# A change to a kernel

A Trainium2 kernel in Tile for eight cores. Each change is traced through the code before it is run; then its result is given, and at the end why.

## The inputs

From the reference program:

~~~python
D_MODEL = 1024
BATCH = 1
SEQ = 256
DEPTH = 2
D_MIX = D_MODEL
GLA_HEADS = 4
GLA_DV = D_MIX // 2 // GLA_HEADS
GLA_DK = GLA_DV // 2
GLA_RANK = 16
GLA_GATE_NORM = 16.0
HG_HEADS = 4
HG_DK = 128
HG_DV = D_MIX // 2 // HG_HEADS
CHUNK = 64
D_FF_DENSE = 2816
N_EXPERTS = 8
TOP_K = 2
D_FF_EXPERT = 3584
PLE_DIM = 256
EPS = 1e-6
HEAD_EPS = 1e-5
F_MIN = 1e-6
GLA_QK = GLA_HEADS * GLA_DK
GLA_V = GLA_HEADS * GLA_DV
HG_K = HG_HEADS * HG_DK
HG_V = HG_HEADS * HG_DV
IN_SPLIT_SIZES = (GLA_QK, GLA_QK, GLA_V, GLA_V, GLA_RANK, GLA_RANK,
                  HG_K, HG_K, HG_K, HG_V, HG_V)
D_IN_PROJ = sum(IN_SPLIT_SIZES)
kernel_name = "hybrid_gla_hgrn2_moe_bidir_encoder"
_drawn_inputs = setup_float32
def setup_float32(seed: int = 0) -> dict:
    key = jax.random.key(0)
    ks = jax.random.split(key, 24)
    f32 = jnp.float32
    def nrm(k, shape, fan_in):
        return jax.random.normal(k, shape, f32) * (fan_in ** -0.5)
    def gain(k, shape):
        return 1.0 + 0.05 * jax.random.normal(k, shape, f32)
    n_dense = (DEPTH + 1) // 2
    n_moe = DEPTH // 2
    return {
        "x": jax.random.normal(ks[0], (BATCH, SEQ, D_MODEL), f32),
        "p": jax.random.normal(ks[1], (DEPTH, BATCH, SEQ, PLE_DIM), f32),
        "w_in": nrm(ks[2], (DEPTH, D_MODEL, D_IN_PROJ), D_MODEL),
        "gla_wg2": nrm(ks[3], (DEPTH, 2, GLA_RANK, GLA_QK), GLA_RANK),
        "gla_bg": 0.1 * jax.random.normal(ks[4], (DEPTH, 2, GLA_QK), f32),
        "hg_lb_logits": jax.random.normal(ks[5], (DEPTH, 2, HG_K), f32),
        "gla_onorm": gain(ks[6], (DEPTH, GLA_DV)),
        "hg_onorm": gain(ks[7], (DEPTH, HG_DV)),
        "w_out": nrm(ks[8], (DEPTH, D_MIX, D_MODEL), D_MIX),
        "norm_mix": gain(ks[9], (DEPTH, D_MODEL)),
        "norm_ffn": gain(ks[10], (DEPTH, D_MODEL)),
        "w_dense_gate": nrm(ks[11], (n_dense, D_MODEL, D_FF_DENSE), D_MODEL),
        "w_dense_up": nrm(ks[12], (n_dense, D_MODEL, D_FF_DENSE), D_MODEL),
        "w_dense_down": nrm(ks[13], (n_dense, D_FF_DENSE, D_MODEL), D_FF_DENSE),
        "w_router": nrm(ks[14], (n_moe, D_MODEL, N_EXPERTS), D_MODEL),
        "w_exp_gate": nrm(ks[15], (n_moe, N_EXPERTS, D_MODEL, D_FF_EXPERT), D_MODEL),
        "w_exp_up": nrm(ks[16], (n_moe, N_EXPERTS, D_MODEL, D_FF_EXPERT), D_MODEL),
        "w_exp_down": nrm(ks[17], (n_moe, N_EXPERTS, D_FF_EXPERT, D_MODEL), D_FF_EXPERT),
        "w_ple_proj": nrm(ks[18], (DEPTH, PLE_DIM, D_MODEL), PLE_DIM),
        "w_ple_gate": nrm(ks[19], (DEPTH, D_MODEL, D_MODEL), D_MODEL),
        "norm_ple": gain(ks[20], (DEPTH, D_MODEL)),
        "norm_final": gain(ks[21], (D_MODEL,)),
    }
def setup_float32(seed=0):
    import zlib
    import numpy as np
    out = dict(_drawn_inputs(seed))
    spreads = {}
    factors = {}
    for name, (base, spread) in spreads.items():
        noise = np.random.default_rng([zlib.crc32(name.encode()), seed]).standard_normal(out[name].shape)
        drawn = base * np.exp(spread * noise) if base else spread * noise
        out[name] = __import__('jax').numpy.asarray(drawn.astype(out[name].dtype))
    for name, factor in factors.items():
        out[name] = (out[name] * factor).astype(out[name].dtype)
    return out
def setup_inputs():
    return {k: jnp.asarray(v).astype(jnp.bfloat16) for k, v in setup_float32(0).items()}
~~~

## The kernel

This version passes the check below. Parts that the changes do not touch are left out, as marked.

~~~python
import numpy as np
import concourse.bass as bass
from concourse import mybir
BF = mybir.dt.bfloat16
F32 = mybir.dt.float32
AF = mybir.ActivationFunctionType
ALU = mybir.AluOpType
EX = ("core_a", "core_b", "hbm")
GROUPS = [list(range(8))]
D = 1024
HALVES = (64, 32, 16, 8, 4)
def input_shard_spec():
    return {
        "w_dense_gate": (None, None, EX),
        "w_dense_up": (None, None, EX),
        "w_dense_down": (None, EX, None),
        "w_exp_gate": (None, EX, None, None),
        "w_exp_up": (None, EX, None, None),
        "w_exp_down": (None, EX, None, None),
    }
def _decay_consts():
    T = 256
    s = np.arange(T)[:, None]
    t = np.arange(T)[None, :]
    def level(h):
        a = (t // (2 * h)) * 2 * h
        up = t >= a + h
        return np.where(up, (s >= a + h) & (s <= t), (s > t) & (s <= a + h - 1)).astype(np.float32)
    def pair(h):
        return ((s // (2 * h) == t // (2 * h)) & (s % (2 * h) < h) & (t % (2 * h) >= h)).astype(np.float32)
    r = (t // 4) * 4 + 1
    diag = ((s > r) & (s <= t)).astype(np.float32) - ((s > t) & (s <= r)).astype(np.float32)
    lv = [level(h) for h in HALVES]
    m = [pair(h) for h in HALVES] + [((s // 4 == t // 4) & (s <= t)).astype(np.float32)]
    cross = level(128)
    out = []
    for d in range(2):
        f = (lambda a: a) if d == 0 else (lambda a: a[::-1, ::-1])
        lo = lambda a: f(a)[:128, :128]
        hi = lambda a: f(a)[128:, 128:]
        cols = [hi(cross), lo(-diag), lo(cross)] + [lo(a) for a in lv] + [lo(diag)]
        cols += [lo(a) for a in m]
        on = np.ones((128, 128), np.float32)
        on[:, 0] = d == 0
        on[:, 1] = d == 1
        cols += [on]
        out.append(np.concatenate(cols, axis=1))
    return np.stack(out)
def kernel(tc, ins, outs):
    import ml_dtypes
    nc = tc.nc
    out = outs[0]
    bf = ml_dtypes.bfloat16
    NPL = 16
    CAP = 88
    dcon = nc.inline_tensor(_decay_consts().astype(bf), name="decay_consts")
    eye = nc.inline_tensor(np.eye(128, dtype=np.float32).astype(bf), name="eye_const")
    tric = nc.inline_tensor(np.triu(np.ones((128, 128), np.float32), 1).astype(bf), name="tri_const")
    selc = nc.inline_tensor(np.repeat(np.eye(8, dtype=np.float32)[:, None, :], 128, axis=1).copy(), name="sel_const")
    pid = nc.sync.partition_id()
    head = pid // 2
    dirn = pid % 2
    with (
        tc.sbuf_pool(name="keep", bufs=1) as keep,
        tc.sbuf_pool(name="wts", bufs=1) as wp,
        tc.sbuf_pool(name="exps", bufs=4) as ep,
        tc.sbuf_pool(name="work", bufs=1) as wk,
        tc.sbuf_pool(name="work2", bufs=1) as wk2,
        tc.psum_pool(name="ps", bufs=1) as pp,
    ):
        nc.scalar.preload_act_table_set("natural_log_exp_and_others")
        jobs = []
        def dma(out, in_):
            jobs.append((out, in_))
        def cost(ap):
            n = 1
            for d in ap.shape:
                n *= d
            return n * 2 / 330e3 * (2 if ap.shape[-1] * 2 < 512 else 1)
        def issue(budget=1e9, after=None):
            while jobs and budget > 0.4:
                o, a = jobs.pop(0)
                budget -= cost(o)
                d = nc.sync.dma_start(out=o, in_=a)
                if after is not None:
                    tc.add_manual_dep(
                        d.ins, after.ins.name, mybir.DependencyInfo(mybir.DependencyClass.Sync, mybir.DependencyReason.DATA), reason="loads beside the exchange"
                    )
                    after = None
        sdma = nc.scalar.dma_start
        def yone():
            return pp.tile([128, 512], F32, name="y", tag="y", bufs=2)
        def one():
            return pp.tile([128, 512], F32, name="b", tag="b", bufs=6)
        recv_a = [keep.tile([128, 8, 2, 32], BF, name=f"recv_a{l}") for l in range(2)]
        recv_b = [keep.tile([128, 8, 32], BF, name=f"recv_b{l}") for l in range(2)]
        recv_v = keep.tile([128, 8, 8, 32], BF, name="recv_v")
        recv_p = [keep.tile([128, 8, 4, 32], BF, name=f"recv_p{h}") for h in range(2)]
        recv_u = keep.tile([128, 8, 8, 32], BF, name="recv_u")
        recv_f = recv_u[:].rearrange("p k r t -> p k (r t)")
        xt = wk2.tile([128, 2, 1024], BF, name="xt", tag="sm0")
        nc.sync.dma_start(out=xt[:, 0, :], in_=ins["x"][0, 0:128, :])
        sdma(out=xt[:, 1, :], in_=ins["x"][0, 128:256, :])
        def load_win(l):
            w = wp.tile([128, 8, 784], BF, name="win", tag="win")
            src = ins["w_in"][l].rearrange("(k p) c -> p k c", p=128)
            segs = [
                (0, 16, 1536 + dirn * 16),
                (144, 128, 2080 + head * 128 + dirn * 512),
                (16, 64, 256 + head * 64),
                (80, 64, head * 64),
                (272, 128, 1568 + head * 128),
                (656, 128, 1024 + head * 128 + dirn * 2592),
                (400, 128, 512 + head * 128),
                (528, 128, 3104 + head * 128),
            ]
            g2 = wp.tile([128, 64], BF, name="wg2", tag="wg2")
            for i, (o, n, c) in enumerate(segs):
                dma(out=w[:, :, o : o + n], in_=src[:, :, bass.ds(c, n)])
                if i == 1:
                    dma(out=g2[0:16, :], in_=ins["gla_wg2"][l, bass.ds(dirn, 1), :, bass.ds(head * 64, 64)].rearrange("o r c -> (o r) c"))
                    dma(out=g2[16:17, :], in_=ins["gla_bg"][l, bass.ds(dirn, 1), bass.ds(head * 64, 64)])
            return w, g2
        def load_square(name, l, tag):
            w = wp.tile([128, 8, 1024], BF, name=tag, tag=tag)
            src = ins[name][l].rearrange("(k p) c -> p k c", p=128)
            for i in range(8):
                dma(out=w[:, i, :], in_=src[:, i, :])
            return w
        def load_ple(l):
            pj = wp.tile([128, 2, 1024], BF, name="wplp", tag="wplp")
            dma(out=pj[:], in_=ins["w_ple_proj"][l].rearrange("(k p) c -> p k c", p=128))
            return load_square("w_ple_gate", l, "wple"), pj
        idn = keep.tile([128, 128], BF, name="idn")
        sdma(out=idn[:], in_=eye[:, :])
        rows = keep.tile([128, 128], BF, name="rows")
        wide = keep.tile([128, 512], BF, name="wide")
        nc.vector.memset(wide[:], 1.0)
        nc.vector.memset(rows[:], 0.0)
        sdma(out=rows[0:16, :], in_=ins["norm_mix"][:, :].rearrange("l (k c) -> (l k) c", c=128))
        win0 = load_win(0)
        dc = keep.tile([128, NPL, 128], BF, name="dc")
        jobs.insert(7, (dc[:], dcon[bass.ds(dirn, 1)].rearrange("o s (a t) -> (o s) a t", t=128)))
        issue()
        rdma = nc.gpsimd.dma_start
        r0 = 16
        for nm in ("norm_ffn", "norm_ple"):
            rdma(out=rows[r0 : r0 + 16, :], in_=ins[nm][:, :].rearrange("l (k c) -> (l k) c", c=128))
            r0 += 16
        rdma(out=rows[48:56, :], in_=ins["norm_final"][:].rearrange("(k c) -> k c", c=128))
        rdma(out=rows[56:58, :], in_=ins["gla_onorm"][:, :])
        rdma(out=rows[58:60, :], in_=ins["hg_onorm"][:, :])
        xown = wk.tile([32, 1024], BF, name="xown", tag="hid")
        dma(out=xown[:], in_=ins["x"][0, bass.ds(pid * 32, 32), :])
        pown = wk.tile([32, 2, 256], BF, name="pown", tag="st")
        dma(out=pown[:], in_=ins["p"][:, 0, bass.ds(pid * 32, 32), :].rearrange("l t c -> t l c"))
        lbrows = keep.tile([1, 2, 128], BF, name="lbrows")
        lbcols = keep.tile([2, 128], BF, name="lbcols")
        lsrc = ins["hg_lb_logits"][:, bass.ds(dirn, 1), bass.ds(head * 128, 128)]
        dma(out=lbcols[:], in_=lsrc.rearrange("l o c -> (l o) c"))
        dma(out=lbrows[:], in_=lsrc.rearrange("l o c -> o l c"))
        sel = keep.tile([128, 8], F32, name="sel")
        dma(out=sel[:], in_=selc[bass.ds(pid, 1)].rearrange("o p e -> (o p) e"))
        wr = keep.tile([128, 8, 8], BF, name="wr")
        dma(out=wr[:], in_=ins["w_router"][0].rearrange("(k p) e -> p k e", p=128))
        tri = keep.tile([128, 128], BF, name="tri")
        dma(out=tri[:], in_=tric[:, :])
        iot = keep.tile([128, 256], F32, name="iot")
        nc.gpsimd.iota(iot[:], [[1, 256]], base=0, channel_multiplier=0, allow_small_or_imprecise_dtypes=True)
        small = jobs[:]
        del jobs[:]
        wout0 = load_square("w_out", 0, "wout")
        for i, job in enumerate(small):
            jobs.insert(2 * i + 1, job)
        wdg = wp.tile([128, 8, 352], BF, name="wdg")
        dma(out=wdg[:], in_=ins["w_dense_gate"][0].rearrange("(k p) f -> p k f", p=128))
        wdu = wp.tile([128, 8, 352], BF, name="wdu")
        dma(out=wdu[:], in_=ins["w_dense_up"][0].rearrange("(k p) f -> p k f", p=128))
        wdd = wp.tile([128, 3, 1024], BF, name="wdd")
        dma(out=wdd[:, 0:2, :], in_=ins["w_dense_down"][0, 0:256, :].rearrange("(k p) c -> p k c", p=128))
        dma(out=wdd[0:96, 2, :], in_=ins["w_dense_down"][0, 256:352, :])
        last = jobs[-2:]
        del jobs[-2:]
        issue()
        jobs.extend(last)
        ones = keep.tile([128, 128], BF, name="ones")
        nc.vector.memset(ones[:], 1.0)
        zer = keep.tile([128, 128], BF, name="zer")
        nc.vector.memset(zer[:], 0.0)
        onesd = keep.tile([128, 128], BF, name="onesd")
        nc.vector.memset(onesd[:], 1.0 / 1024)
        onesv = keep.tile([128, 128], BF, name="onesv")
        nc.vector.memset(onesv[:], 1.0 / 128)
        epsD = keep.tile([128, 1], F32, name="epsD")
        nc.vector.memset(epsD[:], 1e-6)
        epsH = keep.tile([128, 1], F32, name="epsH")
        nc.vector.memset(epsH[:], 1e-5)
        vecs = keep.tile([128, 128], F32, name="vecs")
        mixw = keep.tile([128, 16], F32, name="mixw")
        def warm(n):
            p = one()
            for i in range(n):
                nc.tensor.matmul(p[:], onesd[:], wide[:], start=True, stop=True)
        def opened(p, n, parts=128):
            nc.tensor.matmul(p[0:parts, 0:n], zer[:, 0:parts], wide[:, 0:n], start=True, stop=False)
            return p
        nmix = lambda l, k: mixw[:, 8 * l + k : 8 * l + k + 1]
        nffn = lambda l: vecs[:, 16 + 8 * l : 24 + 8 * l]
        nple = lambda l: vecs[:, 32 + 8 * l : 40 + 8 * l]
        nfin = vecs[:, 48:56]
        def rstd_of(ps, eps, dst, scale=1.0):
            nc.scalar.activation(dst, ps, AF.Ln, bias=eps, scale=scale)
            nc.scalar.activation(dst, dst, AF.Exp, scale=-0.5)
        ss = wk.tile([128, 2], F32, name="ss")
        junk = wk.tile([128, 1024], BF, name="junk", tag="t2a")
        junk2 = wk2.tile([128, 1024], BF, name="junk2", tag="sm1")
        warm(9)
        pt = one()
        nc.tensor.matmul(pt[:, 0:16], rows[0:16, :], idn[0:16, 0:16], start=True, stop=True)
        nc.scalar.activation(junk[:], xt[:, 0, :], AF.Square, accum_out=ss[:, 0:1])
        nc.vector.tensor_tensor_reduce(junk2[:], xt[:, 1, :], xt[:, 1, :], 1.0, 0.0, ALU.mult, ALU.add, ss[:, 1:2])
        rs = wk.tile([128, 2], F32, name="rs")
        rstd_of(ss[:], epsD[:], rs[:], scale=1.0 / 1024)
        nc.vector.tensor_copy(mixw[:], pt[:, 0:16])
        xs = wk2.tile([128, 2, 1024], BF, name="xs", tag="sm1")
        for j in range(2):
            nc.vector.tensor_scalar(xs[:, j, :], xt[:, j, :], rs[:, j : j + 1], None, ALU.mult)
        uT = wk.tile([128, 8, 256], BF, name="uT", tag="t4b")
        for k in range(8):
            pt = one()
            for j in range(2):
                nc.tensor.matmul(pt[:, 128 * j : 128 * j + 128], xs[:, j, 128 * k : 128 * k + 128], idn[:], start=True, stop=True)
            if k % 2 == 0:
                nc.vector.tensor_scalar(uT[:, k, :], pt[:, 0:256], nmix(0, k), None, ALU.mult)
            else:
                nc.scalar.activation(uT[:, k, :], pt[:, 0:256], AF.Copy, scale=nmix(0, k))
        hres = keep.tile([128, 8, 32], F32, name="hres")
        hf = hres[:].rearrange("p k t -> p (k t)")
        pT = keep.tile([128, 2, 2, 32], BF, name="pT")
        lbc = keep.tile([128, 4], F32, name="lbc")
        lbt = keep.tile([128, 4, 128], F32, name="lbt")
        def own_tokens():
            pt = one()
            for k in range(8):
                nc.tensor.matmul(pt[:, 32 * k : 32 * k + 32], xown[:, 128 * k : 128 * k + 128], idn[0:32, 0:32], start=True, stop=True)
            nc.vector.tensor_copy(hf, pt[:, 0:256])
            pt = one()
            for l in range(2):
                for k in range(2):
                    c = 32 * (2 * l + k)
                    nc.tensor.matmul(pt[:, c : c + 32], pown[:, l, 128 * k : 128 * k + 128], idn[0:32, 0:32], start=True, stop=True)
            nc.scalar.copy(pT[:].rearrange("p a b t -> p (a b t)"), pt[:, 0:128])
        def lower_bounds():
            pt = one()
            nc.tensor.matmul(pt[:, 0:2], lbcols[:], idn[0:2, 0:2], start=True, stop=True)
            nc.vector.tensor_copy(lbc[:, 2:4], pt[:, 0:2])
            nc.vector.tensor_tensor(lbc[:, 0:1], lbc[:, 2:3], lbc[:, 3:4], ALU.subtract)
            nc.vector.tensor_scalar(lbc[:, 0:1], lbc[:, 0:1], 40.0, -40.0, ALU.min, ALU.max)
            nc.scalar.activation(lbc[:, 1:2], lbc[:, 0:1], AF.Exp)
            nc.vector.tensor_scalar(lbc[:, 2:3], lbc[:, 1:2], 1.0, None, ALU.add)
            nc.vector.reciprocal(lbc[:, 2:3], lbc[:, 2:3])
            nc.vector.tensor_tensor(lbc[:, 3:4], lbc[:, 1:2], lbc[:, 2:3], ALU.mult)
            pt = one()
            nc.tensor.matmul(pt[:, 0:256], ones[0:1, :], lbrows[:].rearrange("p a b -> p (a b)"), start=True, stop=True)
            nc.vector.tensor_copy(lbt[:, 0:2, :].rearrange("p a b -> p (a b)"), pt[:, 0:256])
            nc.vector.tensor_tensor(lbt[:, 0, :], lbt[:, 0, :], lbt[:, 1, :], ALU.subtract)
            nc.vector.tensor_scalar(lbt[:, 0, :], lbt[:, 0, :], 40.0, -40.0, ALU.min, ALU.max)
            nc.scalar.activation(lbt[:, 1, :], lbt[:, 0, :], AF.Exp)
            nc.vector.tensor_scalar(lbt[:, 2, :], lbt[:, 1, :], 1.0, None, ALU.add)
            nc.vector.reciprocal(lbt[:, 2, :], lbt[:, 2, :])
            nc.vector.tensor_tensor(lbt[:, 3, :], lbt[:, 1, :], lbt[:, 2, :], ALU.mult)
        def local_norm(wvec, dst):
            sq = wk2.tile([128, 8, 32], BF, name="sq")
            nc.vector.tensor_tensor(sq[:], hres[:], hres[:], ALU.mult)
            p = one()
            for k in range(8):
                nc.tensor.matmul(p[:, 0:32], onesd[:], sq[:, k, :], start=k == 0, stop=k == 7)
            rr = wk2.tile([128, 32], F32, name="rr")
            rstd_of(p[:, 0:32], epsD[:], rr[:])
            hw = wk2.tile([128, 8, 32], F32, name="hw")
            nc.gpsimd.tensor_tensor(hw[:], hres[:], wvec.unsqueeze(2).to_broadcast([128, 8, 32]), ALU.mult)
            for h in range(2):
                i = nc.vector.tensor_tensor(dst[:, 4 * h : 4 * h + 4], hw[:, 4 * h : 4 * h + 4], rr[:].unsqueeze(1).to_broadcast([128, 4, 32]), ALU.mult)
            return i
        def mixer(l, u, win, g2, wout):
            mm = nc.tensor.matmul
            as3 = lambda a: a.rearrange("p (s t) -> p s t", t=32)
            send_a = wk2.tile([128, 8, 2, 32], BF, name="send_a")
            send_b = wk2.tile([128, 8, 32], BF, name="send_b")
# ... lines 290 to 296 left out
            glr = wk2.tile([32, 256], BF, name="glr")
            nc.gpsimd.memset(glr[:], 1.0)
            nc.vector.tensor_copy(glr[0:16, :], pa[0:16, 0:256])
            pga = one()
            for j in range(2):
                mm(pga[:, 64 * j : 64 * j + 64], glr[0:17, 128 * j : 128 * j + 128], g2[0:17, :], start=True, stop=True)
            ga = pga[:, 0:128]
            pk = one()
            for c, w0, sw in ((0, 16, 0), (128, 16, 1), (256, 80, 0)):
                for k in range(8):
                    for j in range(2):
                        mm(pk[64 * j : 64 * j + 64, c : c + 128], win[:, k, w0 : w0 + 64], u(k, 1 - j if sw else j), start=k == 0, stop=k == 7, tile_position=(0, 64 * j))
            gm = wk2.tile([128, 3, 128], F32, name="gm")
            nc.scalar.activation(gm[:, 1, :], ga, AF.Abs)
# ... lines 311 to 313 left out
            gg = wk2.tile([128, 2, 64], BF, name="gg")
            nc.vector.tensor_tensor(gg[:].rearrange("p a b -> p (a b)"), gm[:, 0, :], gm[:, 2, :], ALU.subtract)
            zz = [wk.tile([128, 1024], F32, name=n, tag=n) for n in ("z", "e", "sg")]
            z, e, sg = zz
            gh = wk2.tile([128, 2, 128], BF, name="gh")
# ... lines 319 to 323 left out
            if l == 0:
                nc.vector.tensor_scalar(ghf, sg[:, t4], -1.0, float(np.log(1e-6)), ALU.mult, ALU.max)
            else:
                nc.scalar.activation(sg[:, t4], sg[:, t4], AF.Exp, scale=-1.0)
                s3 = sg[:, t4].rearrange("p (a b) -> p a b", a=2)
# ... lines 329 to 331 left out
            gkq = wk2.tile([128, 3, 128], BF, name="gkq")
            nc.vector.tensor_copy(gkq[:].rearrange("p a b -> p (a b)"), pk[:, 0:384])
            def exps(pes, lw, j, pos):
                if j == 0:
                    mm(pes[0], lw, dc[:, 1:5, :], start=True, stop=True, **pos)
                else:
                    mm(pes[0][:, 0:128], lw, dc[:, 1, :], start=True, stop=True, **pos)
                    mm(pes[0][:, 128:256], lw, dc[:, 0, :], start=True, stop=True, **pos)
                    mm(pes[0][:, 256:512], lw, dc[:, 3:5, :], start=True, stop=True, **pos)
                mm(pes[1], lw, dc[:, 5:9, :], start=True, stop=True, **pos)
            pe = [yone(), yone()]
            for j in range(2):
                exps([p[64 * j : 64 * j + 64, :] for p in pe], gg[:, j, :], j, dict(tile_position=(0, 64 * j)))
            px = one()
            for j in range(2):
                mm(px[64 * j : 64 * j + 64, 0:128], gg[:, 1 - j, :], dc[:, 0 if j == 0 else 2, :], start=True, stop=True, tile_position=(0, 64 * j))
            ehg = []
            def hg_exps(j):
                ps = [yone(), yone()] if j else [one(), one()]
                exps([p[:] for p in ps], gh[:, j, :], j, {})
                return ps
            def hg_decays(ps):
                eh = wk2.tile([128, 8, 128], BF, name="ee", bufs=3)
                for i in range(2):
                    nc.scalar.activation(eh[:, 4 * i : 4 * i + 4, :].rearrange("p a b -> p (a b)"), ps[i][:], AF.Exp)
                ehg.append(eh)
# ... lines 358 to 366 left out
            ee = wk2.tile([128, 8, 128], BF, name="ee", bufs=3)
            for i in range(2):
                nc.scalar.activation(ee[:, 4 * i : 4 * i + 4, :].rearrange("p a b -> p (a b)"), pe[i][:], AF.Exp, scale=1.0 / 16)
            if l:
                nc.scalar.activation(ghf, sg[:, t4], AF.Ln)
            else:
                hg_decays(pe0)
            ex = wk2.tile([128, 128], BF, name="ex")
            nc.scalar.activation(ex[:], px[:, 0:128], AF.Exp, scale=1.0 / 16)
            qt = wk2.tile([128, 1, 7, 128], BF, name="qt")
            kt = wk2.tile([128, 1, 7, 128], BF, name="kt")
            kx = wk2.tile([128, 128], BF, name="kx")
            b7 = [128, 7, 128]
            nc.vector.tensor_tensor(qt[:, 0], ee[:, 1:8, :], gkq[:, 2:3, :].to_broadcast(b7), ALU.mult)
            nc.vector.tensor_tensor(kt[:, 0], ee[:, 0:7, :], gkq[:, 0:1, :].to_broadcast(b7), ALU.mult)
            nc.gpsimd.tensor_tensor(kx[:], ex[:], gkq[:, 1, :], ALU.mult)
            hq = wk2.tile([128, 256], BF, name="hq")
            hk = wk2.tile([128, 256], BF, name="hk")
# ... lines 385 to 390 left out
            for t in (t2, t1):
                nc.scalar.activation(sg[:, t], sg[:, t], AF.Exp, scale=-1.0)
            omlb = 1.0 if l == 0 else lbc[:, 3:4]
            nc.vector.scalar_tensor_tensor(hk[:], e[:, 0:256], omlb, sg[:, 0:256], ALU.mult, ALU.mult)
            nc.vector.scalar_tensor_tensor(hq[:], z[:, 256:512], 128.0**-0.5, sg[:, 256:512], ALU.mult, ALU.mult)
# ... lines 396 to 401 left out
            qt2 = wk2.tile([128, 2, 7, 128], BF, name="qt2")
            kt2 = wk2.tile([128, 2, 7, 128], BF, name="kt2")
            def planes(j):
                sl = slice(128 * j, 128 * j + 128)
                nc.vector.tensor_tensor(qt2[:, j], ehg[j][:, 1:8, :], hq[:, sl].unsqueeze(1).to_broadcast(b7), ALU.mult)
                nc.vector.tensor_tensor(kt2[:, j], ehg[j][:, 0:7, :], hk[:, sl].unsqueeze(1).to_broadcast(b7), ALU.mult)
            pl = [(2, 1), (3, 2), (4, 3), (5, 4), (6, 5), (0, 6)]
            def scores(kx_, kk, qq, sm, j):
                p1 = one()
                p2 = one()
                mm(p2[:, 0:128], kx_, qq(0), start=True, stop=True)
                for i in range(2):
                    mm(p2[:, 128 + 128 * i : 256 + 128 * i], kk(pl[4 + i][0]), qq(pl[4 + i][1]), start=True, stop=True)
                for i in range(4):
                    mm(p1[:, 128 * i : 128 * i + 128], kk(pl[i][0]), qq(pl[i][1]), start=True, stop=True)
                raw = wk2.tile([128, 2, 128], BF, name="raw", bufs=2)
                nc.scalar.copy(raw[:].rearrange("p a b -> p (a b)"), p2[:, 128:384])
                nc.gpsimd.tensor_tensor(sm[:, j, 5:7, :], raw[:], dc[:, 13:15, :], ALU.mult)
                nc.scalar.activation(sm[:, j, 4, :], p2[:, 0:128], AF.Copy, scale=fwdcol if j else bwdcol)
                nc.vector.tensor_tensor(sm[:, j, 0:4, :], p1[:].rearrange("p (a b) -> p a b", b=128), dc[:, 9:13, :], ALU.mult)
                return p2
            def attend(kind, p2, sm, j):
                vo = 128 * kind
                o = p2[:, 384:512]
                for i in (0, 1, 2, 3, 4, 5, 6):
                    mm(o, vv[:, 1 - j if i == 4 else j, vo : vo + 128], sm[:, j, i, :], start=i == 0, stop=i == 6)
                if kind:
                    return nc.scalar.copy(send_b[:, 4 * j : 4 * j + 4, :], as3(o))
                return nc.scalar.activation(send_a[:, 4 * j : 4 * j + 4, 0, :], as3(o), AF.Copy, scale=0.125)
            sm = [wk2.tile([128, 2, 7, 128], BF, name=f"sm{i}", tag=f"sm{i}") for i in range(2)]
# ... lines 432 to 435 left out
            planes(1)
            pv = one()
            for j in range(2):
                for k in range(8):
                    mm(pv[:, 256 * j : 256 * j + 256], u(k, j), win[:, k, 400:656], start=k == 0, stop=k == 7)
            vv = wk2.tile([128, 2, 256], BF, name="vv")
            nc.scalar.copy(vv[:].rearrange("p a b -> p (a b)"), pv[:])
            attend(0, pg[0], sm[0], 0)
            sent = attend(0, pg[1], sm[0], 1)
            cc.remote_dma_broadcast_einops(
                recv_a[l][:].rearrange("p r a b -> p r (a b)"), send_a[:].rearrange("p r a b -> p r (a b)"), remote_sem=sem["o%da" % l], rearrange="R p S f -> S p R f"
            )
            issue(2.6 if l else 2.2, sent)
            ph0 = sh0(0)
            ph1 = sh0(1)
            attend(1, ph0, sm[1], 0)
            sent = attend(1, ph1, sm[1], 1)
            cc.remote_dma_broadcast_einops(recv_b[l][:], send_b[:], remote_sem=sem["o%db" % l], rearrange="R p S f -> S p R f")
            after_send(l, sent)
            cc.wait_inc(sem["o%da" % l], 16, acquire=[recv_a[l][:]])
            cc.wait_inc(sem["o%db" % l], 16, acquire=[recv_b[l][:]])
            ra = recv_a[l][:].rearrange("p (h d) k t -> p h d k t", d=2)
            rb = recv_b[l][:].rearrange("p (h d) t -> p h d t", d=2)
            b4 = lambda a: a.rearrange("p (h t) -> p h t", t=32)
            pn = one()
            pm = opened(one(), 256)
            ys = []
            for kind in range(2):
                o = wk2.tile([128, 128], F32, name=f"osum{kind}")
                osq = wk2.tile([128, 128], BF, name=f"osq{kind}")
                rr = wk2.tile([128, 128], F32, name=f"rro{kind}")
                y = wk2.tile([128, 4, 32], BF, name=f"y{kind}")
                o0, o1 = (rb[:, :, 0, :], rb[:, :, 1, :]) if kind else (ra[:, :, 0, 0, :], ra[:, :, 1, 0, :])
                nc.vector.tensor_tensor(b4(o[:]), o0, o1, ALU.add)
                nc.vector.tensor_tensor(osq[:], o[:], o[:], ALU.mult)
                pnk = pn[:, 128 * kind : 128 * kind + 128]
                mm(pnk, onesv[:], osq[:], start=True, stop=True)
                rstd_of(pnk, epsH[:], rr[:])
                nc.vector.tensor_tensor(b4(o[:]), b4(o[:]), ra[:, :, kind, 1, :], ALU.mult)
# ... lines 475 to 480 left out
        def ple_proj(l, pj):
            pr = one()
            for m in range(8):
                for c in range(2):
                    nc.tensor.matmul(pr[:, 32 * m : 32 * m + 32], pj[:, c, 128 * m : 128 * m + 128], pT[:, l, c, :], start=c == 0, stop=c == 1)
            prs = wk2.tile([128, 256], F32, name="prs", tag="gm")
            nc.scalar.activation(prs[:], pr[:, 0:256], AF.Copy, scale=0.5)
            return prs
        def ple(l, w, prs, pg):
            mm = nc.tensor.matmul
            u3 = wk2.tile([128, 8, 32], BF, name="u3")
            sq = wk2.tile([128, 8, 32], BF, name="sq")
            for h in range(2):
                H = slice(4 * h, 4 * h + 4)
# ... lines 495 to 497 left out
            rr = wk2.tile([128, 32], F32, name="rr")
# ... lines 499 to 506 left out
            gz = wk2.tile([128, 256], F32, name="gz")
# ... lines 508 to 514 left out
        def gather(dst, src, name, pat="R p k t -> S p k R t", between=None):
            for h in range(2):
                H = slice(4 * h, 4 * h + 4)
                cc.remote_dma_broadcast_einops(dst[:, H], src[:, H], remote_sem=sem[name + "ab"[h]], repeat=pat)
            if between:
                between()
            for h in range(2):
                cc.wait_inc(sem[name + "ab"[h]], 16, acquire=[dst[:, 4 * h : 4 * h + 4]])
        def glu(dst, pg, n, parts):
            eg = wk2.tile([128, 256], F32, name="eg", bufs=2)
            P = slice(0, parts)
            nc.scalar.activation(eg[P, 0:n], pg[P, 0, :], AF.Silu)
            return nc.vector.tensor_tensor(dst, eg[P, 0:n], pg[P, 1, :], ALU.mult)
        def send_partials(l, part, h):
            cc.remote_dma_broadcast_einops(
                recv_p[h][:].rearrange("p r a b -> p r (a b)"), part[h].rearrange("p r a b -> p r (a b)"), remote_sem=sem["p%d%s" % (l, "ab"[h])], rearrange="R p S f -> S p R f"
            )
        def fold_partials(l):
            n = 5 if l else 8
            for h in range(2):
                cc.wait_inc(sem["p%d%s" % (l, "ab"[h])], 16, acquire=[recv_p[h][:]])
            for h in range(2):
# ... lines 537 to 541 left out
                for r in range(n):
                    nc.tensor.matmul(p[:, 0:128], idn[:], rp(r), start=r == 0, stop=r == n - 1)
                nc.vector.tensor_tensor(hh, hh, p[:, 0:128], ALU.add)
        wrow = [keep.tile([128, 1], F32, name=f"wrow{l}") for l in range(2)]
        fwdcol = keep.tile([128, 1], F32, name="fwdcol")[:]
        bwdcol = keep.tile([128, 1], F32, name="bwdcol")[:]
        idm = keep.tile([128, 32], F32, name="idm")
        def head_gains():
            pt = one()
            nc.tensor.matmul(pt[:, 0:128], rows[:], idn[:], start=True, stop=True)
            nc.vector.tensor_copy(vecs[:], pt[:, 0:128])
            nc.vector.tensor_copy(fwdcol, dc[:, 15, 0:1])
            nc.vector.reduce_sum(idm[:], idn[:].rearrange("p (q t) -> p t q", t=32), axis=mybir.AxisListType.X)
            nc.vector.tensor_copy(bwdcol, dc[:, 15, 1:2])
            for l in range(2):
                nc.vector.tensor_tensor(wrow[l][:], vecs[:, 56 + l : 57 + l], fwdcol, ALU.mult)
                nc.vector.scalar_tensor_tensor(wrow[l][:], vecs[:, 58 + l : 59 + l], bwdcol, wrow[l][:], ALU.mult, ALU.add)
        names = [n + h for n in ("o0", "v0", "p0", "u", "o1", "v1", "p1", "f") for h in "ab"]
        shared = [t[:] for t in recv_a + recv_b + recv_p + [recv_v, recv_u]]
        with tc.manual_schedule(engines={mybir.EngineType.SP, mybir.EngineType.Activation, mybir.EngineType.PE}), tc.collective(replica_groups=GROUPS, shared_outs=shared, sems=16) as cc:
            sem = dict(zip(names, cc.sems))
            flat2 = lambda a: a.rearrange("p a b -> p (a b)")
            wge = ins["w_exp_gate"][0, 0].rearrange("(k p) f -> p k f", p=128)
            wue = ins["w_exp_up"][0, 0].rearrange("(k p) f -> p k f", p=128)
            wde = ins["w_exp_down"][0, 0].rearrange("(f p) c -> p f c", p=128)
            def load_unit(fp, tag=None):
                if tag == "dense":
                    t = [wp.tile([128, 2048], BF, name="u" + x, tag=x)[:] for x in ("wdg", "wdu", "wdd")]
                elif tag:
                    whole = wp.tile([128, 3, 2048], BF, name="unit", tag=tag)
                    t = [whole[:, i, :] for i in range(3)]
                else:
                    t = [ep.tile([128, 2048], BF, name="ue", tag=x)[:] for x in ("ug", "uu", "ud")]
                eg_ = t[0].rearrange("p (k c) -> p k c", c=256)
                eu_ = t[1].rearrange("p (k c) -> p k c", c=256)
                ed_ = t[2].rearrange("p (k c) -> p k c", c=1024)
                for t_, w_ in ((eg_, wge), (eu_, wue)):
                    for h in range(2):
                        dma(out=t_[:, 4 * h : 4 * h + 4, :], in_=w_[:, 4 * h : 4 * h + 4, 256 * fp : 256 * fp + 256])
                for h in range(2):
                    dma(out=ed_[:, h, :], in_=wde[:, 2 * fp + h, :])
                return eg_, eu_, ed_
            def new_part():
                both = wk2.tile([128, 2, 8, 4, 32], BF, name="part", tag="sm1")
                return [both[:, h] for h in range(2)]
            def store_part(part, mp, pd, add=False):
                srcp = pd[:, 0:512].rearrange("p (m s t) -> p s m t", m=2, t=32)
                dstp = part[mp // 2][:, :, 2 * (mp % 2) : 2 * (mp % 2) + 2, :]
                if add:
                    return nc.vector.tensor_tensor(dstp, dstp, srcp, ALU.add)
                return (nc.vector.tensor_copy if mp % 2 else nc.scalar.copy)(dstp, srcp)
            def after_send(l, sent):
                if l == 0:
                    ple0.extend(load_ple(0))
                    issue(6.4, sent)
                    own_tokens()
                else:
                    units.append(load_unit(5, "win"))
                    issue(5.0, sent)
            ple0 = []
            units = []
            mixer(0, lambda k, j=None: uT[:, k, :] if j is None else uT[:, k, 128 * j : 128 * j + 128], *win0, wout0)
            v = wk2.tile([128, 8, 32], BF, name="v")
            vi = local_norm(nffn(0), v[:])
            win1 = load_win(1)
            def beside_v0():
                issue(12.4, vi)
                lower_bounds()
                nc.scalar.preload_act_table_set("silu_and_others")
                pgs.extend(opened(one(), 512, 96 if f == 2 else 128)[:].rearrange("p (a b) -> p a b", a=2) for f in range(3))
                pds.extend(opened(p, 512) for p in (one(), one(), one(), yone()))
            pgs = []
            pds = []
            gather(recv_v[:], v[:], "v0", between=beside_v0)
            hid = wk.tile([128, 3, 256], BF, name="hid", tag="hid")
            for h in range(2):
                for f in range(3):
                    n = 128 if f < 2 else 96
                    for i, w in enumerate((wdg, wdu)):
                        for k in range(4 * h, 4 * h + 4):
                            nc.tensor.matmul(pgs[f][0:n, i, :], w[:, k, 128 * f : 128 * f + n], flat2(recv_v[:, k]), start=False, stop=k == 7 and i == 1)
                    if h:
                        glu(hid[0:n, f, :], pgs[f], 256, n)
            part = new_part()
            for fs in ((0, 1), (2,)):
                for mp in range(4):
                    pd = pds[mp]
                    for i in range(2):
                        m = 2 * mp + i
                        for f in fs:
                            n = 128 if f < 2 else 96
                            nc.tensor.matmul(pd[:, 256 * i : 256 * i + 256], wdd[0:n, f, 128 * m : 128 * m + 128], hid[0:n, f, :], start=False, stop=f == 2 and i == 1)
            for mp in range(4):
                pi = store_part(part, mp, pds[mp])
# ... lines 636 to 640 left out
            def beside_p0():
                issue(8.0, pi)
                prs.append(ple_proj(0, ple0[1]))
                warm(5)
# ... lines 645 to 649 left out
            u1 = wk2.tile([128, 8, 32], BF, name="u1")
            ui = local_norm(vecs[:, 8:16], u1[:])
            units.extend([load_unit(1), load_unit(2), load_unit(3, "dense"), load_unit(4, "wple")])
            def beside_u():
                issue(17.4, ui)
                warm(8)
            gather(recv_u[:], u1[:], "u", between=beside_u)
            mixer(1, lambda k, j=None: flat2(recv_u[:, k]) if j is None else flat2(recv_u[:, k])[:, 128 * j : 128 * j + 128], *win1, wout1)
            v = wk2.tile([128, 8, 32], BF, name="v")
            vi = local_norm(nffn(1), v[:])
# ... lines 660 to 662 left out
            def beside_v1():
                issue(after=vi)
                prts.append(opened(one(), 16))
                warm(8)
# ... lines 667 to 670 left out
            vtok = wk2.tile([128, 2, 1024], BF, name="vtok", tag="sm0")
            tok_copies = []
            for i in range(2):
                for j in range(2):
                    for k in range(4 * i, 4 * i + 4):
                        nc.tensor.matmul(prt[:, 8 * j : 8 * j + 8], vT(k, j), wr[:, k, :], start=False, stop=k == 7 and j == 1)
                for j in range(2):
                    pv = one()
                    for k in range(4):
                        nc.tensor.matmul(pv[:, 128 * k : 128 * k + 128], vT(4 * i + k, j), idn[:], start=True, stop=True)
                    tok_copies.append((vtok[:, j, 512 * i : 512 * i + 512], pv[:]))
            for d_, s_ in tok_copies[0:2]:
                nc.scalar.copy(d_, s_)
            units.append(load_unit(13))
            ple1 = load_ple(1)
            issue(4.77 + 5.4)
            lg = wk.tile([128, 2, 8], F32, name="lg")
            nc.vector.tensor_copy(lg[:].rearrange("p a b -> p (a b)"), prt[:, 0:16])
            mx = wk.tile([128, 2, 8], F32, name="mx")
            sc = wk.tile([128, 5, 2], F32, name="sc")
            ex = wk.tile([128, 2, 2, 8], F32, name="ex")
# ... lines 692 to 705 left out
            mbf = wk.tile([128, 2], BF, name="mbf")
            nc.vector.tensor_copy(mbf[:], mown)
            ppos = one()
            nc.tensor.matmul(ppos[:, 0:1], tri[:], mbf[:, 0:1], start=True, stop=True)
            nc.tensor.matmul(ppos[:, 1:2], tri[:], mbf[:, 1:2], start=True, stop=False)
            nc.tensor.matmul(ppos[:, 1:2], ones[:], mbf[:, 0:1], start=False, stop=True)
            nc.tensor.matmul(ppos[:, 2:3], ones[:], mbf[:, 0:1], start=True, stop=False)
            nc.tensor.matmul(ppos[:, 2:3], ones[:], mbf[:, 1:2], start=False, stop=True)
            pos = wk.tile([128, 4], F32, name="pos")
            nc.vector.tensor_copy(pos[:, 0:3], ppos[:, 0:3])
            cnt = wk.tile([128, 1], mybir.dt.int32, name="cnt")
# ... lines 717 to 724 left out
            def expert_pass(i0, n, get_unit):
                mm = nc.tensor.matmul
                st = wk.tile([128, 2, n], BF, name="st", tag="st")
                sgt = wk.tile([128, 2, n], BF, name="sgt", tag="sgt")
                for j in range(2):
                    nc.vector.tensor_scalar(st[:, j, :], iot[:, i0 : i0 + n], pos[:, j : j + 1], mown[:, j : j + 1], ALU.is_equal, ALU.mult)
                vg = wk.tile([128, 8, n], BF, name="vg", tag="t2a")
# ... lines 732 to 742 left out
                gt = wk.tile([128, 256], BF, name="gt")
                nc.scalar.copy(gt[0:n, :], pg[0:n, 0:256])
                hes = [wk2.tile([128, 2, 128], BF, name=f"he{i}", tag=f"he{i}") for i in range(2)]
# ... lines 746 to 748 left out
                def down(fp, he, ed_):
                    for f in range(2):
                        for q in range(2):
                            mm(yp[q][:], he[:, f, :], ed_[:, f, 512 * q : 512 * q + 512], start=fp == 0 and f == 0, stop=fp == 13 and f == 1)
                late = None
                for fp in range(14):
# ... lines 755 to 761 left out
                    eg = wk2.tile([128, 256], F32, name="eg", bufs=2)
# ... lines 763 to 768 left out
                ys = wk.tile([128, 1024], BF, name="ys", tag="t4b")
# ... lines 770 to 777 left out
            def reload(fp):
                kept = jobs[:]
                del jobs[:]
                u = load_unit(fp)
                issue()
                jobs.extend(kept)
                return u
# ... lines 785 to 798 left out
            hw = wk2.tile([128, 8, 32], BF, name="v")
            nc.gpsimd.tensor_tensor(hw[:], hres[:], nfin.unsqueeze(2).to_broadcast([128, 8, 32]), ALU.mult)
            sq = wk2.tile([128, 8, 32], BF, name="sq")
# ... lines 802 to 805 left out
            rr = wk2.tile([128, 32], F32, name="rr")
            rt = wk.tile([128, 1], F32, name="rt")
# ... lines 808 to 813 left out
            fo = wk2.tile([128, 256], BF, name="fo")
            for h in range(2):
                P = slice(64 * h, 64 * h + 64)
# ... lines 817 to 826 left out
~~~

## The check

Each version is built for the chip and then run in the instruction-level simulator with its race detector on. The run must end, and the outputs must be finite and agree with the reference within bounds. A version can fail by a data race, a semaphore race, a deadlock, NaN or inf, wrong values, a read of memory that it has not written, or a refusal by the build. The simulator fills memory that was never written with NaN and refuses most reads of bytes that still belong to an earlier tile. Tile gives a tile its slot at its first write; tiles of one tag take their slots in the order in which the code first writes them, while other ready work may be reordered; a deadlock over slots is found when the kernel is built.

## Change 1, to the kernel above

~~~diff
--- before.py
+++ after.py
@@ -40,7 +40,7 @@
         hi = lambda a: f(a)[128:, 128:]
         cols = [hi(cross), lo(-diag), lo(cross)] + [lo(a) for a in lv] + [lo(diag)]
         cols += [lo(a) for a in m]
-        on = np.ones((128, 128), np.float32)
+        on = np.ones((128, 2), np.float32)
         on[:, 0] = d == 0
         on[:, 1] = d == 1
         cols += [on]
@@ -54,8 +54,6 @@
     NPL = 16
     CAP = 88
     dcon = nc.inline_tensor(_decay_consts().astype(bf), name="decay_consts")
-    eye = nc.inline_tensor(np.eye(128, dtype=np.float32).astype(bf), name="eye_const")
-    tric = nc.inline_tensor(np.triu(np.ones((128, 128), np.float32), 1).astype(bf), name="tri_const")
     selc = nc.inline_tensor(np.repeat(np.eye(8, dtype=np.float32)[:, None, :], 128, axis=1).copy(), name="sel_const")
     pid = nc.sync.partition_id()
     head = pid // 2
@@ -132,7 +130,10 @@
             dma(out=pj[:], in_=ins["w_ple_proj"][l].rearrange("(k p) c -> p k c", p=128))
             return load_square("w_ple_gate", l, "wple"), pj
         idn = keep.tile([128, 128], BF, name="idn")
-        sdma(out=idn[:], in_=eye[:, :])
+        tri = keep.tile([128, 128], BF, name="tri")
+        for t, step, op in ((idn, 1, ALU.is_equal), (tri, 1, ALU.is_gt)):
+            nc.gpsimd.memset(t[:], 1.0)
+            nc.gpsimd.affine_select(t[:], t[:], [[step, 128]], op, 0.0, base=0, channel_multiplier=-1)
         rows = keep.tile([128, 128], BF, name="rows")
         wide = keep.tile([128, 512], BF, name="wide")
         nc.vector.memset(wide[:], 1.0)
@@ -140,7 +141,7 @@
         sdma(out=rows[0:16, :], in_=ins["norm_mix"][:, :].rearrange("l (k c) -> (l k) c", c=128))
         win0 = load_win(0)
         dc = keep.tile([128, NPL, 128], BF, name="dc")
-        jobs.insert(7, (dc[:], dcon[bass.ds(dirn, 1)].rearrange("o s (a t) -> (o s) a t", t=128)))
+        jobs.insert(7, (dc[:].rearrange("p a t -> p (a t)")[:, 0:1922], dcon[bass.ds(dirn, 1)].rearrange("o s c -> (o s) c")))
         issue()
         rdma = nc.gpsimd.dma_start
         r0 = 16
@@ -162,9 +163,8 @@
         sel = keep.tile([128, 8], F32, name="sel")
         dma(out=sel[:], in_=selc[bass.ds(pid, 1)].rearrange("o p e -> (o p) e"))
         wr = keep.tile([128, 8, 8], BF, name="wr")
-        dma(out=wr[:], in_=ins["w_router"][0].rearrange("(k p) e -> p k e", p=128))
-        tri = keep.tile([128, 128], BF, name="tri")
-        dma(out=tri[:], in_=tric[:, :])
+        wrows = wk.tile([8, 1024], BF, name="wrows", tag="t2a")
+        dma(out=wrows[:], in_=ins["w_router"][0].rearrange("(k p) e -> k (p e)", p=128))
         iot = keep.tile([128, 256], F32, name="iot")
         nc.gpsimd.iota(iot[:], [[1, 256]], base=0, channel_multiplier=0, allow_small_or_imprecise_dtypes=True)
         small = jobs[:]
@@ -250,6 +250,11 @@
                     c = 32 * (2 * l + k)
                     nc.tensor.matmul(pt[:, c : c + 32], pown[:, l, 128 * k : 128 * k + 128], idn[0:32, 0:32], start=True, stop=True)
             nc.scalar.copy(pT[:].rearrange("p a b t -> p (a b t)"), pt[:, 0:128])
+        def router_weights():
+            pt = one()
+            for e in range(8):
+                nc.tensor.matmul(pt[:, 8 * e : 8 * e + 8], wrows[:].rearrange("k (p e) -> k e p", e=8)[:, e, :], idn[0:8, 0:8], start=True, stop=True)
+            nc.vector.tensor_copy(wr[:], pt[:, 0:64].rearrange("p (e k) -> p k e", e=8))
         def lower_bounds():
             pt = one()
             nc.tensor.matmul(pt[:, 0:2], lbcols[:], idn[0:2, 0:2], start=True, stop=True)
@@ -445,7 +450,7 @@
             cc.remote_dma_broadcast_einops(
                 recv_a[l][:].rearrange("p r a b -> p r (a b)"), send_a[:].rearrange("p r a b -> p r (a b)"), remote_sem=sem["o%da" % l], rearrange="R p S f -> S p R f"
             )
-            issue(2.6 if l else 2.2, sent)
+            issue(2.0 if l else 2.2, sent)
             ph0 = sh0(0)
             ph1 = sh0(1)
             attend(1, ph0, sm[1], 0)
@@ -597,7 +602,7 @@
                     own_tokens()
                 else:
                     units.append(load_unit(5, "win"))
-                    issue(5.0, sent)
+                    issue(6.4, sent)
             ple0 = []
             units = []
             mixer(0, lambda k, j=None: uT[:, k, :] if j is None else uT[:, k, 128 * j : 128 * j + 128], *win0, wout0)
@@ -607,6 +612,7 @@
             def beside_v0():
                 issue(12.4, vi)
                 lower_bounds()
+                router_weights()
                 nc.scalar.preload_act_table_set("silu_and_others")
                 pgs.extend(opened(one(), 512, 96 if f == 2 else 128)[:].rearrange("p (a b) -> p a b", a=2) for f in range(3))
                 pds.extend(opened(p, 512) for p in (one(), one(), one(), yone()))
~~~

### Trace

1. The hunks in diff order.
   - `_decay_consts`: the last block `on` shrinks from 128 columns to 2.
   - `eye` and `tric`: both inline DRAM constants are dropped.
   - `idn`, `tri`: both are now built on GpSimd by `memset` and `affine_select`, in pool `keep`.
   - `dc`: the load covers 1922 of 2048 columns.
   - `wr`: its direct DMA goes. A new `wrows` `[8, 1024]` BF in pool `wk`, tag `t2a`, is loaded instead, and the DMA of `tri` is gone.
   - `router_weights`: eight matmuls into one `b` PSUM tile, then a VectorE copy to `wr`.
   - Mixer `issue` for l=1: 2.6 becomes 2.0.
   - `after_send` for l=1: 5.0 becomes 6.4.
   - `beside_v0`: calls `router_weights()` after `lower_bounds()`.

2. Decay constants. The list is 3 blocks, 5 levels, `lo(diag)`, and 6 masks from `m`, so 15 blocks of 128 make 1920 columns, plus 2 gives 1922. The destination `dc[:].rearrange("p a t -> p (a t)")[:, 0:1922]` and the source `"o s c -> (o s) c"` are both `[128, 1922]`. Are the unwritten columns 1922 to 2047 read? The printed reads are `dc[:, 0..8]`, `dc[:, 9:13]`, `dc[:, 13:15]`, `dc[:, 15, 0:1]` and `dc[:, 15, 1:2]`. Column 15·128+1 = 1921 is the highest, and it is written. Both flag columns are set for each direction. This closes for the printed lines.

3. `idn` and `tri`. With pattern `[[1, 128]]`, base 0 and multiplier −1, the tested value at partition p, column j is j − p. `is_equal` keeps 1.0 on the diagonal, which gives the old identity. `is_gt` keeps j > p, which equals `np.triu(..., 1)`. The fill is 0.0 elsewhere. Both instructions work on SBUF, so the ban on GpSimd touching PSUM is not involved. The in-place select maps element to element and stays on the same partitions as the memset, and Tile adds the semaphores. Later readers such as `nc.tensor.matmul(pt[:, 0:16], rows[0:16, :], idn[0:16, 0:16], ...)` follow the writes in the code. This closes.

4. Arithmetic of `router_weights`. `wrows[k, 8p + e]` holds router row 128k + p, column e. For e = 0 the stationary operand is `[8, 128]` with a free step of 8 elements, and the moving operand is `idn[0:8, 0:8]`. The output `pt[p, 0 + k]` is w[128k + p, 0]. For e = 3 it fills columns 24 to 31, and for e = 7 columns 56 to 63. Each matmul is a complete group with `start=True`, so a later clearing of written bits does not damage finished data. The Trainium skill's PSUM page says that the clear affects bits, not data. The copy reads `"p (e k) -> p k e"`, shape `[128, 8, 8]`, matching `wr`. The first reader of `wr` is the router matmul in layer 1, after this. The values close.

5. The slot of `wrows`. Pool `wk` has `bufs=1`, so tag `t2a` has one slot. Which other tiles use it? The printed ones are `junk = wk.tile([128, 1024], BF, name="junk", tag="t2a")` and `vg` in `expert_pass`. What is the order of first writes? `dma(out=wrows[:], ...)` only queues a job, so the order depends on when `issue` pops it.

6. Following the job list. `small` now holds xown, pown, lbcols, lbrows, sel, wrows: six jobs. After `load_square("w_out", 0, "wout")` puts eight jobs in the list, small job i goes to index 2i + 1: 1, 3, 5, 7, 9, 11. `wrows` sits at 11. Five dense weight jobs follow (gate, up, and two for down, which is four in fact: `wdg`, `wdu`, `wdd[:, 0:2]`, `wdd[0:96, 2]`).

7. Correcting the count in step 6: four dense jobs follow, making 18 in all. `last = jobs[-2:]` holds back only the two `wdd` jobs. The remaining 16, index 11 among them, go out through `issue()` with budget 1e9. Thus the DMA into `wrows` is written in the code before the line `nc.scalar.activation(junk[:], xt[:, 0, :], AF.Square, accum_out=ss[:, 0:1])`, which comes after the memsets and `warm(9)`. The first write of `wrows` precedes that of `junk`, so `wrows` takes the single `t2a` slot.

8. When is that slot free for `junk`? Only after the last access to `wrows`. Its only readers are the eight matmuls of `router_weights`, called in `beside_v0`, which runs as `between` in `gather(recv_v[:], v[:], "v0", between=beside_v0)`. That comes after `mixer(0, ...)` and `local_norm(nffn(0), v[:])`.

9. Can those matmuls run early, before `junk`? They need only `wrows`, `idn` and a `b` tile. But they are traced inside `tc.manual_schedule(engines={... PE})`, which keeps TensorE in written order, so they stand behind every matmul of mixer 0. Independently, their `pt = one()` is of tag `b`, whose tiles are first written in code order. Earlier `b` tiles include those holding the `uT` transposes and the scores of mixer 0.

10. Do those earlier matmuls need `junk`? The activation that writes `junk` also writes `ss[:, 0:1]`. `rstd_of(ss[:], epsD[:], rs[:], ...)` reads `ss`, `xs` is scaled by `rs[:, j : j + 1]`, and the transposes `nc.tensor.matmul(pt[:, 128 * j : ...], xs[:, j, ...], idn[:], ...)` fill `b` tiles and then `uT`. Mixer 0 multiplies `uT` through `u(k, j)`. So all of it waits on `junk`.

11. The cycle: `junk` waits for the release of `wrows`; the release waits for the `router_weights` matmuls; these wait for the `xs` and mixer 0 matmuls; those wait for `rs`, `ss`, and the activation that writes `junk`. Does the reverse order of slots offer an escape? No, because tiles of one tag are first written in the order of the code, and the DMA comes first. For contrast, `xown` on tag `hid` and `pown` on `st` are read in `own_tokens` before the printed later users `hid` and `st` are written, so those loans are harmless; `t2a` has an early user.

12. Remaining places. The changed budgets move only how many queued loads go out at each point; jobs stay in the same list order, and the later `issue(17.4, ui)` and `issue(after=vi)` continue draining. Parts of `expert_pass`, `fold_partials`, `local_norm` and `ple` are left out and do not bear on the cycle.

13. Weighing. The constants, masks and router transpose compute the same values. The `t2a` loan closes a cycle on every schedule, because its links are slot order, data and TensorE order. It would be met at build time, when the slot deadlock is found, before any value is computed. The forecast is a deadlock.

Verdict before the run: it deadlocks (chance of passing: 3 in 100).

### Result

The version deadlocked.

~~~text
concourse.bass_interp.DeadlockException: Deadlock detected!
Tile glr_1107 (needed by I-1108, InstMemset from kernel.py::303) is waiting for a slot of tag 'glr' (without tag= or offset=, a tile's tag is its name) of pool 'work2' (bufs=1); all of that tag's slots are held by glr_298.
Tile junk_200 (needed by I-214, InstActivation from kernel.py::220) is waiting for a slot of tag 't2a' of pool 'work' (bufs=1); all of that tag's slots are held by wrows_162.
If the tiles on a line above must be live at the same time, raise bufs= for their tag or give some of them another tag.
Core 0, ins I-217, InstActivation from kernel.py::212 deadlocked waiting for instruction I-214, InstActivation from kernel.py::220 to complete in instruction I-217
Core 0, ins I-218, InstActivation from kernel.py::213 deadlocked waiting for instruction I-217, InstActivation from kernel.py::212 to complete in instruction I-218
Core 0, ins I-221, InstTensorScalarPtr from kernel.py::227 deadlocked waiting for instruction I-218, InstActivation from kernel.py::213 to complete in instruction I-221
Core 0, ins I-222, InstTensorScalarPtr from kernel.py::227 deadlocked waiting for instruction I-218, InstActivation from kernel.py::213 to complete in instruction I-222
Core 0, ins I-225, InstMatmult from kernel.py::232 deadlocked waiting for instruction I-221, InstTensorScalarPtr from kernel.py::227 to complete in instruction I-225
Core 0, ins I-226, InstMatmult from kernel.py::232 deadlocked waiting for instruction I-222, InstTensorScalarPtr from kernel.py::227 to complete in instruction I-226
Core 0, ins I-226, InstMatmult from kernel.py::232 deadlocked waiting for instruction I-225, InstMatmult from kernel.py::232 to start in instruction I-226
Core 0, ins I-227, InstTensorScalarPtr from kernel.py::234 deadlocked waiting for instruction I-226, InstMatmult from kernel.py::232 to complete in instruction I-227
[cut]
~~~

## Trying a fix

Steps 5 to 11 found this fault. `junk_200`, needed by I-214 at line 220, waits for the only `t2a` slot of pool `work`, held by `wrows_162`; I-217, I-218, I-221 and I-225 follow it. The `glr_1107` line is a consequence; the message is cut. `wrows` needs storage with no user before `router_weights`: tag `ud` of `exps`.

~~~diff
--- before.py
+++ after.py
@@ -164,5 +164,5 @@
         dma(out=sel[:], in_=selc[bass.ds(pid, 1)].rearrange("o p e -> (o p) e"))
         wr = keep.tile([128, 8, 8], BF, name="wr")
-        wrows = wk.tile([8, 1024], BF, name="wrows", tag="t2a")
+        wrows = ep.tile([8, 1024], BF, name="wrows", tag="ud")
         dma(out=wrows[:], in_=ins["w_router"][0].rearrange("(k p) e -> k (p e)", p=128))
         iot = keep.tile([128, 256], F32, name="iot")
~~~

`junk` gets `t2a` at once, so the chain to `router_weights` no longer closes. Tag `ud` has four slots of 4096 bytes per partition; `wrows` takes 2048, so no space is added. The printed `load_unit` calls on it come after `router_weights` in the code, so even a load that reuses its slot waits only for earlier matmuls. The remaining risk is a second fault, hidden so far, in the router transpose, the built masks or the changed load budgets; their traced values hold. Chance of passing: 88 in 100.

The patched version passed the check.

The run confirms that the deadlock came from `wrows` holding the `t2a` slot, and the check found no second fault behind it; it was made in the simulator, not on a chip. The patch cures the fault for the check and keeps all of the change. It gives up one of the four `ud` slots until the matmuls of `router_weights` have read it; the printed users of that tag come later. The new masks, constants and budgets passed together, none tested alone.

## Why change 1 failed

The deciding rule is the check's: a tile takes its slot at its first write, and tiles of one tag are first written in the order in which the code writes them. With `bufs=1`, the later tile then waits for the earlier one's last reader, which must not depend on the later tile's writer. Before the change `wr` was loaded straight into `keep`, so nothing took `t2a` ahead of `junk`.

On a chip. The build stops while the instructions are being ordered, so no program exists and nothing reaches a chip.

The trace in hindsight. The forecast was right, and by the real cause. Step 7 decided it, by showing that the `wrows` job goes out before `junk` is written; steps 8 to 11 closed the cycle.

Step 6 first says "Five dense weight jobs follow"; there are four, one each for `wdg` and `wdu` and two for `wdd`. Step 7 settles this, and its count holds: 8 + 6 + 4 = 18, less the 2 held back, is 16.

The failing build could not test steps 2 to 4, since nothing ran. The patched version keeps those lines, and its outputs agree with the reference within bounds, which supports them together. Step 12 lists `local_norm` among the functions with left-out parts, but it is printed in full; `mixer`, which does have left-out lines, is missing from that list. The links of the cycle are all in printed lines. It wrongly calls `issue(17.4, ui)` later than the changed budgets: both of those are in mixer 1, and `beside_u` issues the 17.4 before `mixer(1, ...)`; of the two named there, only `issue(after=vi)` comes after them. The cycle does not depend on this.

To carry over. When a new tile borrows a tag, find the tile that has to wait for its slot, which with `bufs=1` is the next one first written under that tag. Check that none of the borrower's uses depends, through data, engine order or another slot, on that tile's writer.
